# A change to a kernel

A Trainium2 kernel in Tile. Each change is traced through the code before it is run; then its result is given, and at the end why.

## The inputs

From the reference program:

~~~python
D_MODEL = 1024
BATCH = 1
SEQ = 256
DEPTH = 2
GRID_W = 64
MEM_LEN = 256
HEAD_DIM = 64
Q_BLOCK = 128
ROPE_THETA = 10000.0
LN_EPS = 1e-5
RMS_EPS = 1e-6
NA_HEADS = 4
NA_ROWS = 8
NA_COLS = 16
GQA_HEADS = 8
GQA_KV_HEADS = 2
GQA_GROUP = GQA_HEADS // GQA_KV_HEADS
MLA_HEADS = 4
MLA_Q_RANK = 256
MLA_KV_RANK = 128
MLA_NOPE = 64
MLA_ROPE = 32
MLA_V = 64
N_BRANCH = 3
A_WIDTH = NA_HEADS * HEAD_DIM
B_WIDTH = GQA_HEADS * HEAD_DIM
C_WIDTH = MLA_HEADS * MLA_V
IN_SPLITS = (A_WIDTH, A_WIDTH, A_WIDTH,
             B_WIDTH, GQA_KV_HEADS * HEAD_DIM, GQA_KV_HEADS * HEAD_DIM,
             MLA_Q_RANK, MLA_KV_RANK, MLA_ROPE,
             N_BRANCH * D_MODEL)
IN_COLS = sum(IN_SPLITS)
MEM_HEADS = 4
MEM_HEAD_DIM = D_MODEL // MEM_HEADS
D_FF = ((8 * D_MODEL // 3 + 127) // 128) * 128
N_EXPERTS = 8
TOP_K = 2
N_DENSE = (DEPTH + 1) // 2
N_MOE = DEPTH // 2
ALPHA = (2 * DEPTH) ** 0.25
BETA = (8 * DEPTH) ** -0.25
kernel_name = 'hybrid_natten_gqa_mla_moe_encoder'
~~~

The reference program's inputs, by name, type and shape:

~~~text
x: float32 [1, 256, 1024]
mem: float32 [1, 256, 1024]
emb_ln_g: float32 [1024]
emb_ln_b: float32 [1024]
w_in: float32 [2, 1024, 5024]
na_rpb: float32 [2, 4, 15, 31]
gqa_q_norm: float32 [2, 64]
gqa_k_norm: float32 [2, 64]
mla_q_norm: float32 [2, 256]
mla_kv_norm: float32 [2, 128]
mla_w_uq: float32 [2, 256, 384]
mla_w_ukv: float32 [2, 128, 512]
w_proj_a: float32 [2, 256, 1024]
w_proj_b: float32 [2, 512, 1024]
w_proj_c: float32 [2, 256, 1024]
w_out: float32 [2, 1024, 1024]
mem_wq: float32 [2, 1024, 1024]
mem_wkv: float32 [2, 1024, 2048]
mem_wo: float32 [2, 1024, 1024]
ln_g: float32 [2, 3, 1024]
ln_b: float32 [2, 3, 1024]
ffn_w_gu: float32 [1, 1024, 5632]
ffn_w_down: float32 [1, 2816, 1024]
moe_router: float32 [1, 1024, 8]
moe_w_gu: float32 [1, 8, 1024, 5632]
moe_w_down: float32 [1, 8, 2816, 1024]
~~~

## The kernel

This version passes the check below. Parts that the changes do not touch are left out, as marked.

~~~python
from contextlib import ExitStack
import numpy as np
import concourse.bass as bass
import concourse.tile as tile
from concourse import mybir
FT = mybir.dt.float32
FR = mybir.dt.float32r
BF = mybir.dt.bfloat16
I32 = mybir.dt.int32
U32 = mybir.dt.uint32
AF = mybir.ActivationFunctionType
OP = mybir.AluOpType
AX = mybir.AxisListType
PSUM = bass.MemoryType.PSUM
DEPTH, S, D, M = 2, 256, 1024, 256
GRID_W = 64
NA_ROWS, NA_COLS = 8, 16
DFF, E = 2816, 8
ALPHA = float((2 * DEPTH) ** 0.25)
LN_EPS, RMS_EPS = 1e-5, 1e-6
NEG = -1.0e30
CAP = 128
class Pack:
    def __init__(self, name, K, chunks, groups):
        self.name, self.K, self.chunks, self.groups = name, K, chunks, groups
        self.off, o = {}, 0
        for c, (c0, cn) in enumerate(chunks):
            for g, (k0, kn) in enumerate(groups):
                self.off[c, g] = o
                o += 128 * kn * cn
        self.size = o
    def host(self, w, out):
        w3 = w.reshape(self.K // 128, 128, w.shape[1])
        for c, (c0, cn) in enumerate(self.chunks):
            for g, (k0, kn) in enumerate(self.groups):
                o = self.off[c, g]
                out[o:o + 128 * kn * cn].reshape(128, kn, cn)[:] = \
                    w3[k0:k0 + kn, :, c0:c0 + cn].transpose(1, 0, 2)
def cut(a, b, n):
    return [(i, min(n, b - i)) for i in range(a, b, n)]
ALL = [(0, 8)]
IN_ORDER = [(0, 512), (768, 1952), (512, 768), (1952, 5024)]
P_IN = Pack("w_in", D, cut(1024, 1536, 256) + cut(0, 512, 256) + cut(1952, 5024, 256), ALL)
P_TM = Pack("w_tm", D, [(512, 512), (1536, 416)], cut(0, 8, 4))
P_PROJ = Pack("w_proj", D, cut(0, 1024, 256), ALL)
P_OUT = Pack("w_out", D, cut(0, 1024, 512), cut(0, 8, 4))
P_Q = Pack("mem_wq", D, cut(0, 1024, 256), ALL)
P_K = Pack("mem_wk", D, cut(0, 1024, 256), ALL)
P_V = Pack("mem_wv", D, cut(1024, 2048, 512), cut(0, 8, 4))
P_O = Pack("mem_wo", D, cut(0, 1024, 512), cut(0, 8, 4))
P_FU = Pack("ffn_gu", D, [x for j in range(0, DFF, 256) for x in ((j, 256), (DFF + j, 256))], ALL)
GUC = [x for j in range(6) for x in ((j * 512, min(512, DFF - j * 512)),
                                     (DFF + j * 512, min(512, DFF - j * 512)))]
P_GU = Pack("gu", D, GUC, cut(0, 8, 4))
P_FD = Pack("ffn_dn", DFF, cut(0, 1024, 512), [(0, 2)] + cut(2, 22, 4))
P_DN = Pack("dn", DFF, cut(0, 1024, 512), cut(0, 22, 4))
MIX = [P_IN, P_TM, P_PROJ, P_OUT, P_Q, P_K, P_V, P_O]
def _rope(seq, rot):
    t = np.arange(seq)
    row = (t // GRID_W).astype(np.float32)
    col = (t % GRID_W).astype(np.float32)
    n = rot // 4
    inv = (10000.0 ** (-np.arange(n, dtype=np.float32) / np.float32(n))).astype(np.float32)
    ang = np.concatenate([row[:, None] * inv, col[:, None] * inv], axis=-1).astype(np.float32)
    c, s = np.cos(ang), np.sin(ang)
    cc = np.concatenate([c, c], 1).astype(np.float32)
    ss = np.concatenate([-s, s], 1).astype(np.float32)
    return np.ascontiguousarray(np.stack([cc, ss], 1).reshape(2, 128, 2, rot).transpose(1, 0, 2, 3))
def _bias(rpb):
    t = np.arange(S)
    r, c = t // GRID_W, t % GRID_W
    c0 = np.clip(c - NA_COLS // 2, 0, GRID_W - NA_COLS)
    inside = (c[None, :] >= c0[:, None]) & (c[None, :] < c0[:, None] + NA_COLS)
    dr = r[None, :] - r[:, None] + NA_ROWS - 1
    dc = np.clip(c[None, :] - c[:, None] + NA_COLS - 1, 0, 2 * NA_COLS - 2)
    out = np.full((DEPTH, 4, S, S), NEG, np.float32)
    out[:, :, inside] = rpb[:, :, dr[inside], dc[inside]]
    return np.ascontiguousarray(out.reshape(DEPTH, 4, 2, 128, S).transpose(0, 1, 3, 2, 4))
# ... lines 79 to 122 left out
def bcast(ap, off, n):
    return bass.AP(tensor=ap.tensor, offset=ap.offset + off, ap=[[0, 128], [1, n]])
def f32(ap):
    return ap.bitcast(FT)
class K:
    def __init__(self, ctx, tc, I, out):
        self.tc, self.nc, self.I, self.out = tc, tc.nc, I, out
        nc = self.nc
        P = lambda **kw: ctx.enter_context(tc.tile_pool(**kw))
        self.const = P(name="const", bufs=1)
        self.wp = P(name="wp", bufs=3)
        self.hl = None
        self.tp = P(name="tp", bufs=1)
        self.nT = 0
        self.xp = P(name="xp", bufs=2)
        self.sm = P(name="sm", bufs=4)
        self.mm = P(name="mm", bufs=3, space=PSUM)
        self.ps = P(name="ps", bufs=2, space=PSUM)
        c = self.const
        self.idn = c.tile([128, 128], FT, name="idn")
        nc.sync.dma_start(self.idn, I["eye"])
        self.half = c.tile([128, 1], FT, name="half")
        nc.vector.memset(self.half, -0.5)
        self.raws = [(self.wp, "raw")]
        self.cuts = 2
        self.piece = (1024, 6)
        self.base = {}
        o = 0
        for l in range(DEPTH):
            for p in MIX:
                self.base[p.name, l] = o
                o += p.size
    def unit(self, src, base, pk, c, g, blocks=False):
        nc = self.nc
        cn, (k0, kn) = pk.chunks[c][1], pk.groups[g]
        n = kn * cn
        pool, tag = self.raws[0]
        self.raws.append(self.raws.pop(0))
        raw = pool.tile([128, kn, cn], FT, name="raw", tag=tag, bufs=3 if pool is self.wp else 1)
        nc.sync.dma_start(raw.rearrange("p k c -> p (k c)"),
                          bass.AP(tensor=src.tensor, offset=src.offset + base + pk.off[c, g], ap=[[n, 128], [1, n]]))
        kp = kn if blocks else self.piece[0] // cn
        out = []
        for a, b in [(0, c) for c in range(cn // 128)] if blocks else [(k, 0) for k in range(0, kn, kp)]:
            ks = slice(a, min(kn, a + kp))
            cs = slice(b * 128, b * 128 + 128) if blocks else slice(0, cn)
            shape = [128, ks.stop - a, cs.stop - cs.start]
            hi, lo = (self.hl.tile(shape, FR, name=z, tag=z, bufs=self.piece[1]) for z in ("hi", "lo"))
            nc.scalar.activation(hi, raw[:, ks, cs], AF.Copy)
            m = -(-shape[1] // self.cuts)
            for k in range(0, shape[1], m):
                kk = slice(k, min(k + m, shape[1]))
                nc.vector.tensor_tensor(lo[:, kk], raw[:, a:][:, kk, cs], f32(hi[:, kk]), op=OP.subtract)
            out.append((k0 + a, shape[1], hi, lo))
        return out
    def chunk(self, src, base, pk, c, blocks=False):
        return [u for g in range(len(pk.groups)) for u in self.unit(src, base, pk, c, g, blocks)]
    def mix(self, pk, l, c, blocks=False):
        return self.chunk(self.I["wm"], self.base[pk.name, l], pk, c, blocks)
    def mm3(self, out, a, b, first, last, **kw):
        t = self.nc.tensor
        t.matmul(out, a[0], b[0], start=first, stop=False, **kw)
        t.matmul(out, a[0], b[1], start=False, stop=False, **kw)
        t.matmul(out, a[1], b[0], start=False, stop=last, **kw)
    def tm(self, ps, xT, units, t0, KT=8, first=True):
        for k0, kn, hi, lo in units:
            for k in range(kn):
                kk = k0 + k
                self.mm3(ps, [x[:, kk, t0:t0 + 128] for x in xT], (hi[:, k], lo[:, k]),
                         first and kk == 0, kk == KT - 1)
    def fm(self, ps, xT, unit, ks=range(8)):
        k0, kn, hi, lo = unit
        for k in ks:
            self.mm3(ps, (hi[:, k], lo[:, k]), [x[:, k, :] for x in xT], k == ks[0], k == ks[-1])
    def split(self, src, hi, lo, scale=None):
        nc = self.nc
        if scale is None:
            nc.scalar.activation(hi, src, AF.Copy)
            nc.vector.tensor_tensor(lo, src, f32(hi), op=OP.subtract)
        else:
            nc.scalar.activation(hi, src, AF.Copy, scale=scale)
            nc.vector.scalar_tensor_tensor(lo, src, scale, f32(hi), op0=OP.mult, op1=OP.subtract)
    def T8(self, name, move=1):
        self.nT += move
        return [self.tp.tile([128, 8, S], FR, name=name + s, tag=f"T{self.nT % 2}{s}") for s in "hl"]
    def load_ln(self, i):
        gb = self.wp.tile([128, 2, 2, D // 2], FT, name="gb", tag="raw")
        for h in range(2):
            self.nc.sync.dma_start(gb[:, h].rearrange("p a d -> p (a d)"), bcast(self.I["lnv"], (2 * i + h) * D, D))
        return gb
    def rsqrt(self, out, v, n):
        self.nc.gpsimd.tensor_tensor(out, v, self.half.to_broadcast([128, n]), op=OP.pow)
    def stats(self, y, t, i):
        if t == i == 0:
            self.st = [self.sm.tile([128, 2, 6], FT, name="st") for _ in range(2)]
        self.nc.vector.bn_stats(self.st[t][:, i], y[:, t, i * 512:(i + 1) * 512])
    def ln(self, y, t, gb, out, then=None):
        nc = self.nc
        ag = self.sm.tile([128, 2], FT, name="ag")
        nc.vector.bn_aggr(ag, self.st[t])
        rs = self.sm.tile([128, 2], FT, name="rs")
        nc.vector.tensor_scalar(rs[:, 1:2], ag[:, 1:2], LN_EPS, None, op0=OP.add)
        self.rsqrt(rs[:, 0:1], rs[:, 1:2], 1)
        for i in range(2):
            cs = slice(i * 512, i * 512 + 512)
            nc.vector.scalar_tensor_tensor(out[:, t, cs], y[:, t, cs], ag[:, 0:1], gb[:, i, 0],
                                           op0=OP.subtract, op1=OP.mult)
            nc.vector.scalar_tensor_tensor(out[:, t, cs], out[:, t, cs], rs[:, 0:1], gb[:, i, 1],
                                           op0=OP.mult, op1=OP.add)
            if then:
                then(i)
    def ln_all(self, y, i, gb=None):
# ... lines 235 to 237 left out
        for t in range(2):
            def transpose(j):
                p = self.ps.tile([128, 4, 128], FT, name="pt", tag="t")
                for b in range(4):
                    c = (4 * j + b) * 128
                    nc.tensor.transpose(p[:, b, :], y[:, t, c:c + 128], self.idn)
                self.split(p, *(z[:, 4 * j:4 * j + 4, t * 128:(t + 1) * 128] for z in xT))
            self.ln(y, t, gb, y, transpose)
        return xT
    def residual(self, units_of, xT, x):
        for i in range(2):
            u = units_of(i)
            for t in range(2):
                p = self.mm.tile([128, 512], FT, name="pm", tag="mm")
                self.tm(p, xT, u, t * 128)
                self.add(x, t, i, p)
    def add(self, x, t, i, p):
        a = x[:, t, i * 512:i * 512 + 512]
        self.nc.vector.scalar_tensor_tensor(a, a, ALPHA, p, op0=OP.mult, op1=OP.add)
        self.stats(x, t, i)
    def fm_unit(self, xT, u):
        p = self.mm.tile([128, 2, S], FT, name="pm", tag="mm")
        for b in range(2):
            self.fm(p[:, b], xT, u[b])
        return p
    def tm_unit(self, xT, u):
        p = self.mm.tile([128, 2, u[0][2].shape[2]], FT, name="pm", tag="mm")
        for t in range(2):
            self.tm(p[:, t], xT, u, t * 128)
        return p
    def scores(self, qs, ks):
        ps = [self.ps.tile([128, 2, S], FT, name="psc", tag="s") for _ in qs]
        n = len(qs[0])
        for t in range(2):
            for i in range(n):
                for a, b in ((0, 0), (0, 1), (1, 0)):
                    for p, q, k in zip(ps, qs, ks):
                        self.nc.tensor.matmul(p[:, t], q[i][a][:, t * 128:(t + 1) * 128], k[i][b],
                                              start=i + a + b == 0, stop=i == n - 1 and a == 1)
        return ps
    def softmax(self, pool, p, bias):
        nc = self.nc
        nm = self.sm.tile([128, 2], FT, name="nm")
        sm = self.sm.tile([128, 2], FT, name="sums")
        e = pool.tile([128, 2, S], FT, name="e", tag="e", bufs=4 if pool.name.startswith("mx") else 3)
        src = p
        if bias is not None:
            nc.vector.tensor_tensor(e, p, bias, op=OP.add)
            src = e
        nc.vector.tensor_reduce(nm, src, axis=AX.X, op=OP.max, negate=True)
        for t in range(2):
            nc.scalar.activation(e[:, t], src[:, t], AF.Exp, bias=nm[:, t:t + 1], accum_out=sm[:, t:t + 1])
        r = self.sm.tile([128, 2], FT, name="r")
# ... lines 291 to 294 left out
    def turned(self, pool, e):
        nc = self.nc
        pt = self.ps.tile([128, 2, S], FT, name="ptr", tag="t")
        for kt in range(2):
            for t in range(2):
                nc.tensor.transpose(pt[:, kt, t * 128:(t + 1) * 128], e[:, t, kt * 128:(kt + 1) * 128], self.idn)
        eT = [pool.tile([128, 2, S], FR, name="eT" + s, tag="eT" + s, bufs=2)
              for s in "hl"]
        self.split(pt, *eT)
        return eT
    def pair(self, pool, qs, ks, vs, biases, dst):
        ps = self.scores([[q] for q in qs], [[k] for k in ks])
        es = [self.softmax(pool, p, b) for p, b in zip(ps, biases)]
        eTs = [self.turned(pool, e) for e in es]
        o = self.ps.tile([64, 2, S], FT, name="pv", tag="o", bufs=1)
        for i in range(2):
            for kt in range(2):
                self.mm3(o[:, i], [z[:, kt] for z in vs[i]], [z[:, kt] for z in eTs[i]], kt == 0, kt == 1)
            self.split(o[:, i], *(z[i * 64:i * 64 + 64] for z in dst))
    def head_p(self, pool, q, k):
        return self.softmax(pool, self.scores([q], [k])[0], None)
    def head_out(self, pool, e, v, put):
        eT = self.turned(pool, e)
        for j in range(v[0].shape[2] // 128):
            o = self.ps.tile([128, S], FT, name="pv", tag="o", bufs=1)
            for kt in range(2):
                self.mm3(o, [z[:, kt, j * 128:j * 128 + 128] for z in v], [z[:, kt, :] for z in eT],
                         kt == 0, kt == 1)
            put(j, o)
    def rope(self, pool, out, x, tab, H, n):
        nc = self.nc
        h = n // 2
        cb = tab[:, 0, None, :].to_broadcast([128, H, n])
        t = pool.tile([128, H, n], FT, name="rt", tag="e", bufs=4)
        for a, b in ((0, h), (h, 0)):
            nc.vector.tensor_tensor(t[:, :, a:a + h], x[:, :, b:b + h],
                                    tab[:, 1, None, a:a + h].to_broadcast([128, H, h]), op=OP.mult)
        nc.vector.tensor_tensor(out, x, cb, op=OP.mult)
        nc.vector.tensor_tensor(out, out, t, op=OP.add)
    def qk(self, A, name):
        return [A.tile([128, 4, S], FR, name=name + z, tag="qk" + z, bufs=3) for z in "hl"]
    def mixer(self, l, x, xT):
        nc, tc, I = self.nc, self.tc, self.I
        with tc.tile_pool(name=f"mx{l}", bufs=1) as A:
            z2, z3 = (self.tp.tile([128, 2, n], FT, name="z" + s, tag=f"T{(self.nT + 1) % 2}{s}")
# ... lines 340 to 343 left out
            def gate(i, c):
                g = A.tile([128, 2, S], FT, name="g2", bufs=2) if i else gt[:, c]
                nc.scalar.activation(g, self.fm_unit(xT, self.mix(P_IN, l, 4 + 4 * i + c, True)), AF.Tanh, scale=0.5)
                gts[i, c] = g
            av = [A.tile([128, 2, 256], FR, name="av" + s) for s in "hl"]
            cv = [A.tile([128, 2, 4, 64], FR, name="cv" + s) for s in "hl"]
            bv = [A.tile([128, 2, 128], FR, name="bv" + s) for s in "hl"]
            with tc.tile_pool(name=f"mb{l}", bufs=1) as B:
# ... lines 352 to 357 left out
            gt = A.tile([128, 4, 2, S], FT, name="gt")
# ... lines 359 to 374 left out
            for j in range(2):
                bias = []
                for i in range(2):
                    bias.append(A.tile([128, 2, S], FT, name="bias", tag="bias", bufs=2))
# ... lines 379 to 390 left out
    def latent_w(self, l, A, B):
        nc, I = self.nc, self.I
        mg = B.tile([128, 3], FT, name="mg")
        nc.sync.dma_start(mg, I["mg"][l])
        raw = self.wp.tile([128, 2048], FT, name="raw", tag="raw")
# ... lines 396 to 398 left out
        uqs = A.tile([128, 2, 2, 384], FR, name="uqs", tag="gt")
# ... lines 400 to 402 left out
        ukvs = [A.tile([128, 512], FR, name="ukv" + s, tag="g2", bufs=2) for s in "hl"]
        self.split(ukv, *ukvs, scale=mg[:, 2:3])
        return uqs, ukvs
    def latent_in(self, l, xT, z, av):
        u = self.mix(P_TM, l, 1)
        for t in range(2):
            p = self.mm.tile([128, 512], FT, name="pm", tag="mm")
            self.tm(p[:, :416], xT, u, t * 128)
            self.nc.scalar.activation(z[:, t], p[:, :160], AF.Copy)
            self.split(p[:, 160:416], *(v[:, t] for v in av))
    def latent(self, l, z3, cv, uqs, ukvs, A, B):
        nc, I = self.nc, self.I
        tcc = B.tile([128, 2, 2, 32], FT, name="tcc")
        nc.sync.dma_start(tcc, I["rope_c"])
        kr = B.tile([128, 2, 1, 32], FT, name="kr")
        cq, ck = self.qk(A, "cq"), self.qk(A, "ck")
        for t in range(2):
            ts = slice(t * 128, t * 128 + 128)
            ss = self.sm.tile([128, 2], FT, name="ss")
            junk = A.tile([128, 256], FT, name="junk", tag="e", bufs=4)
# ... lines 423 to 426 left out
            rs = self.sm.tile([128, 2], FT, name="rs2")
            self.rsqrt(rs, ss, 2)
            p = self.ps.tile([128, 4, 128], FT, name="pt", tag="t")
            for j in range(3):
                nc.tensor.transpose(p[:, j, :], z3[j // 2][:, t, j % 2 * 128:j % 2 * 128 + 128], self.idn)
            cT = [A.tile([128, 3, 128], FR, name="cT" + s, tag="eT" + s, bufs=2) for s in "hl"]
            self.split(p[:, :3], *cT)
            zq = A.tile([128, 4, 96], FT, name="zq", tag="bias", bufs=2)
            kf = A.tile([128, 4, 96], FT, name="kf", tag="bias", bufs=2)
            p = self.ps.tile([128, 512], FT, name="pu", tag="s")
# ... lines 437 to 439 left out
            p = self.ps.tile([128, 4, 2, 64], FT, name="pu", tag="s")
            self.mm3(p.rearrange("p a b c -> p (a b c)"), [z[:, 2] for z in cT], ukvs, True, True)
            nc.scalar.activation(kf[:, :, :64], p[:, :, 0], AF.Copy, scale=rs[:, 1:2])
            nc.scalar.activation(cv[0][:, t], p[:, :, 1], AF.Copy, scale=rs[:, 1:2])
            nc.vector.scalar_tensor_tensor(cv[1][:, t], p[:, :, 1], rs[:, 1:2], f32(cv[0][:, t]),
                                           op0=OP.mult, op1=OP.subtract)
            self.rope(A, zq[:, :, 64:], zq[:, :, 64:], tcc[:, t], 4, 32)
            self.rope(A, kr[:, t], z3[1][:, t, None, 128:], tcc[:, t], 1, 32)
            nc.vector.tensor_copy(kf[:, :, 64:], kr[:, t].to_broadcast([128, 4, 32]))
            for src, dst in ((zq, cq), (kf, ck)):
                p = self.ps.tile([128, 4, 128], FT, name="pt", tag="t")
# ... lines 451 to 454 left out
    def grouped_in(self, l, xT, z2, bv):
        nc = self.nc
        u = self.mix(P_TM, l, 0)
        for t in range(2):
            p = self.mm.tile([128, 512], FT, name="pm", tag="mm")
            self.tm(p, xT, u, t * 128)
            nc.scalar.activation(z2[:, t, :512], p, AF.Copy)
        p = self.tm_unit(xT, self.mix(P_IN, l, 0))
        nc.scalar.activation(z2[:, :, 512:], p[:, :, :128], AF.Copy)
        self.split(p[:, :, 128:], *bv)
    def grouped(self, l, z2, A, B, between):
        nc, I = self.nc, self.I
        gt = A.tile([128, 2, 4, 64], FT, name="gqk", tag="bias", bufs=2)
# ... lines 468 to 470 left out
        tab = A.tile([128, 2, 2, 2, 64], FT, name="tab", tag="bias", bufs=2)
# ... lines 472 to 476 left out
        bk = [A.tile([128, 1, S], FR, name="bk" + s) for s in "hl"]
        for t in range(2):
            ts = slice(t * 128, t * 128 + 128)
            zt = z2[:, t].rearrange("p (h d) -> p h d", d=64)
            ss = self.sm.tile([128, 10], FT, name="ss10")
            for h0, h1 in ((0, 8), (8, 10)):
                junk = A.tile([128, h1 - h0, 64], FT, name="junk", tag="e", bufs=4)
                nc.scalar.activation(junk, zt[:, h0:h1], AF.Square)
                nc.vector.tensor_reduce(ss[:, h0:h1], junk, axis=AX.X, op=OP.add)
            nc.vector.tensor_scalar(ss[:, :8], ss[:, :8], 64 * RMS_EPS, None, op0=OP.add)
            nc.vector.tensor_scalar(ss[:, 8:], ss[:, 8:], 1.0 / 64, RMS_EPS, op0=OP.mult, op1=OP.add)
            rs = self.sm.tile([128, 10], FT, name="rs10")
            self.rsqrt(rs, ss, 10)
            qp = A.tile([128, 4, 2, 64], FT, name="qp", tag="e", bufs=4)
# ... lines 491 to 497 left out
            p = self.ps.tile([128, 4, 128], FT, name="pt", tag="t")
# ... lines 499 to 501 left out
            p = self.ps.tile([128, 4, 128], FT, name="pt", tag="t")
# ... lines 503 to 507 left out
    def merge(self, l, c, gt, yT, mT, A):
        nc = self.nc
        u = self.mix(P_PROJ, l, c, True)
        m = A.tile([128, 2, S], FT, name="m", tag="e", bufs=4)
        for i, ks in ((0, range(0, 2)), (1, range(4, 8)), (2, range(2, 4))):
            p = self.ps.tile([128, 2, S], FT, name="pp", tag="s")
            for b in range(2):
                self.fm(p[:, b], yT, u[b], ks)
            if i == 0:
                nc.vector.scalar_tensor_tensor(m, gt[i], 1.0, p, op0=OP.add, op1=OP.mult)
            else:
                t = A.tile([128, 2, S], FT, name="mt", tag="e", bufs=4)
                nc.vector.scalar_tensor_tensor(t, gt[i], 1.0, p, op0=OP.add, op1=OP.mult)
                nc.vector.tensor_tensor(m, m, t, op=OP.add)
        self.split(m, *(z[:, 2 * c:2 * c + 2] for z in mT), scale=0.5)
    def mem_in(self, A):
        raw = self.wp.tile([128, 8, M], FT, name="memr", tag="raw")
        self.nc.sync.dma_start(raw, self.I["memT"])
        self.mT = [A.tile([128, 8, M], FR, name="mem" + s) for s in "hl"]
        self.split(raw, *self.mT)
    def mem_keys(self, l, A, between):
        self.kT = [A.tile([128, 8, M], FR, name="mk" + s) for s in "hl"]
        for c in range(4):
            self.mem_k(l, c)
            if c == 0:
                r = between()
        return r
    def mem_k(self, l, c):
        self.split(self.fm_unit(self.mT, self.mix(P_K, l, c, True)), *(z[:, 2 * c:2 * c + 2] for z in self.kT))
    def mem_v(self, l, c):
        u = self.mix(P_V, l, c)
        for t in range(2):
            p = self.mm.tile([128, 512], FT, name="pm", tag="mm")
            self.tm(p, self.mT, u, t * 128)
            self.split(p, *(z[:, t, c * 512:c * 512 + 512] for z in self.v))
    def cross(self, l, x, A, keys):
        self.mem_in(A)
        self.v = [A.tile([128, 2, D], FR, name="mv" + s) for s in "hl"]
        norm = lambda: self.ln_all(x, 1 + 3 * l)
        if keys:
            xT, ahead = self.mem_keys(l, A, norm), 0
        else:
            xT, ahead = norm(), 1
            self.mem_v(l, 0)
# ... lines 552 to 555 left out
        def out(h, e):
            def put(j, o):
                self.split(o, *(z[:, 2 * h + j, :] for z in oT))
            self.head_out(A, e, [z[:, :, h * 256:h * 256 + 256] for z in self.v], put)
        before = None
        for h in range(4):
            e = self.head_p(A, [[z[:, 2 * h + i] for z in qT] for i in range(2)],
                            [[z[:, 2 * h + i] for z in self.kT] for i in range(2)])
            if h in ((0, 2), (1,))[ahead]:
                self.mem_v(l, ahead + ((0, 2), (1,))[ahead].index(h))
            if before:
                out(*before)
            before = (h, e)
        out(*before)
        self.residual(lambda c: self.mix(P_O, l, c), oT, x)
    def ffn(self, x, xT, A):
        nc, I = self.nc, self.I
        if True:
            hT = [A.tile([128, 22, S], FR, name="hT" + s, bufs=1) for s in "hl"]
            for j in range(11):
                sa = A.tile([128, 2, S], FT, name="sa")
                nc.scalar.activation(sa, self.fm_unit(xT, self.chunk(I["wf"], 0, P_FU, 2 * j, True)), AF.Silu)
                h = A.tile([128, 2, S], FT, name="h")
# ... lines 579 to 581 left out
            p = {(t, c): (self.ps if t else self.mm).tile([128, 512], FT, name="pd", tag="s" if t else "mm")
                 for t in range(2) for c in range(2)}
            for g in range(len(P_FD.groups)):
                u = [self.unit(I["wf"], P_FU.size, P_FD, c, g) for c in range(2)]
                for t in range(2):
                    for c in range(2):
                        self.tm(p[t, c], hT, u[c], t * 128, KT=22)
            for t in range(2):
                for c in range(2):
                    self.add(x, t, c, p[t, c])
    def route(self, x, xT, A, B):
        nc, I = self.nc, self.I
        wr = B.tile([128, 8, E], FT, name="wr", tag="hT")
        nc.sync.dma_start(wr, I["wr"])
        wrs = B.tile([128, 8, 2, E], FR, name="wrs", tag="st")
        self.split(wr, wrs[:, :, 0], wrs[:, :, 1])
        ji = B.tile([128, 128], I32, name="ji", tag="hT")
        nc.gpsimd.iota(ji, pattern=[[1, 128]], base=0, channel_multiplier=-1)
        before = B.tile([128, 128], BF, name="before", tag="h")
        nc.vector.tensor_scalar(before, ji, 0.0, None, op0=OP.is_gt)
        ones = B.tile([128, 128], BF, name="ones", tag="st")
        nc.vector.memset(ones, 1.0)
        io = A.tile([128, S], FT, name="io")
        nc.gpsimd.iota(io, pattern=[[1, S]], base=0, channel_multiplier=0, allow_small_or_imprecise_dtypes=True)
        self.io = io
        lt = B.tile([2 * E, S], FT, name="lt", tag="sl", bufs=1)
        sel = A.tile([128, 2, E], BF, name="sel")
        gate = A.tile([128, 2, E], FT, name="gate")
        for t in range(2):
            ts = slice(t * 128, t * 128 + 128)
            p = self.ps.tile([2 * E, 128], FT, name="plt", tag="o", bufs=1)
            for k in range(8):
                for i in range(2):
                    nc.tensor.matmul(p, wrs[:, k].rearrange("p a e -> p (a e)"), xT[i][:, k, ts],
                                     start=k == 0 and i == 0, stop=k == 7 and i == 1)
            nc.vector.tensor_copy(lt[:, ts], p)
            p = self.ps.tile([128, 2, E], FT, name="pr", tag="t")
            nc.tensor.transpose(p.rearrange("p a e -> p (a e)"), lt[:, t * 128:t * 128 + 128], self.idn[:16, :16])
            lg = self.sm.tile([128, 2, E], FT, name="lg")
            nc.vector.tensor_copy(lg[:, 0], p[:, 0])
            nc.vector.tensor_tensor(lg[:, 1], lg[:, 0], p[:, 1], op=OP.add)
            mx = self.sm.tile([128, 8], FT, name="mx")
            ix = self.sm.tile([128, 8], U32, name="ix")
            nc.vector.max(mx, lg[:, 1])
            nc.vector.max_index(ix, mx, lg[:, 1])
            fx = self.sm.tile([128, 8], FT, name="fx")
            nc.vector.tensor_copy(fx, ix)
            w = self.sm.tile([128, 4], FT, name="w")
            nc.vector.tensor_tensor(w[:, 0:1], mx[:, 1:2], mx[:, 0:1], op=OP.subtract)
            nc.scalar.activation(w[:, 1:2], w[:, 0:1], AF.Exp)
            nc.vector.tensor_scalar(w[:, 0:1], w[:, 1:2], 1.0, None, op0=OP.add)
            nc.vector.reciprocal(w[:, 2:3], w[:, 0:1])
            nc.vector.tensor_tensor(w[:, 3:4], w[:, 1:2], w[:, 2:3], op=OP.mult)
            oh = self.sm.tile([128, 2, E], FT, name="oh")
            for i in range(2):
                nc.vector.tensor_scalar(oh[:, i], io[:, :E], fx[:, i:i + 1], None, op0=OP.is_equal)
            nc.vector.tensor_tensor(sel[:, t], oh[:, 0], oh[:, 1], op=OP.add)
            nc.vector.tensor_scalar(gate[:, t], oh[:, 0], w[:, 2:3], None, op0=OP.mult)
            nc.vector.scalar_tensor_tensor(gate[:, t], oh[:, 1], w[:, 3:4], gate[:, t], op0=OP.mult, op1=OP.add)
        pos = A.tile([128, 2, E], FT, name="pos")
        for t in range(2):
            p = self.ps.tile([128, 2, E], FT, name="pr", tag="t")
            if t:
                nc.tensor.matmul(p[:, 0], ones, sel[:, 0], start=True, stop=False)
            nc.tensor.matmul(p[:, 0], before, sel[:, t], start=not t, stop=True)
            nc.vector.scalar_tensor_tensor(pos[:, t], p[:, 0], 1.0, sel[:, t], op0=OP.add, op1=OP.mult)
            nc.vector.tensor_scalar(pos[:, t], pos[:, t], -1.0, None, op0=OP.add)
        p = self.ps.tile([128, 2, E], FT, name="pr", tag="t")
        for t in range(2):
            nc.tensor.matmul(p[:, 0], ones, sel[:, t], start=not t, stop=bool(t))
        cnt = A.tile([128, E], FT, name="cnt")
        nc.vector.tensor_copy(cnt, p[:, 0])
        full = A.tile([128, E], I32, name="full")
        nc.vector.tensor_scalar(full, cnt, CAP / 2, None, op0=OP.is_gt)
        at = A.tile([128, E], I32, name="at")
        wide = A.tile([128, E], FT, name="wide")
        nc.vector.tensor_scalar(wide, cnt, CAP / 2, CAP / 2, op0=OP.is_gt, op1=OP.mult)
        nc.vector.tensor_scalar(at, wide, CAP / 2, None, op0=OP.add)
        self.full, self.at = ([nc.values_load(z[0:1, e:e + 1], engines=[g], min_val=lo, max_val=hi)
                               for e in range(E)]
                              for z, g, lo, hi in ((full, mybir.EngineType.PE, 0, 1),
                                                   (at, mybir.EngineType.DVE, CAP // 2, CAP)))
        most = A.tile([128, 1], FT, name="most")
        nc.vector.tensor_reduce(most, cnt, axis=AX.X, op=OP.max)
        self.over = A.tile([128, 1], I32, name="over")
        nc.vector.tensor_copy(self.over, most)
        pos2 = A.tile([128, 2, E], FT, name="pos2")
        less = A.tile([128, 2, E], FT, name="less")
        nc.vector.tensor_scalar(less[:, 0], cnt, CAP / 2, None, op0=OP.is_le)
        nc.vector.tensor_scalar(less[:, 1], less[:, 0], CAP / 2 + 1, None, op0=OP.mult)
        for t in range(2):
            nc.vector.tensor_tensor(pos2[:, t], pos[:, t], less[:, 0], op=OP.mult)
            nc.vector.tensor_tensor(pos2[:, t], pos2[:, t], less[:, 1], op=OP.add)
            nc.vector.tensor_tensor(pos2[:, t], pos2[:, t], sel[:, t], op=OP.mult)
            nc.vector.tensor_scalar(pos2[:, t], pos2[:, t], -1.0, None, op0=OP.add)
        self.pos2 = pos2
        fold = A.tile([128, E, CAP // 2], FR, name="fold")
# ... lines 679 to 681 left out
        gs = A.tile([128, 2, E, 2], FR, name="gs")
        self.split(gate, gs[:, :, :, 0], gs[:, :, :, 1])
        xs = [A.tile([128, 2, D], FR, name="xs" + s) for s in "hl"]
        for i in range(2):
            cs = slice(i * 512, i * 512 + 512)
            self.split(x[:, :, cs], *(z[:, :, cs] for z in xs))
        return pos, gs, xs
    def experts(self, c, pos, gs, xs, acc, A, early=()):
        down, self.later = None, []
        ahead = self.gather(c, 0, pos, xs, A)
        for e in range(E):
            if e % 2 == 0:
                pair = ahead
            one = dict(pair, c=c, e=e, i=e % 2, xe=pair["xg"][e % 2])
            self.places(c, e)
            for j in range(6):
                if e == 1 and j == 0:
                    self.raws = [z for z in self.raws if z not in early]
                hT = self.up(one, j, A)
                self.cuts = 1
                if down:
                    self.down(*down, gs, acc, A)
                down = (one, j, hT)
                if e % 2 and e < E - 1 and j == 1:
                    ahead = self.gather(c, e + 1, pos, xs, A)
        self.drain()
        self.down(*down, gs, acc, A)
        self.drain()
    def drain(self):
        while self.later:
            self.flush()
    def places(self, c, e):
        self.full_e, self.at_e = (1, CAP) if c else (self.full[e], self.at[e])
    def low(self, n=CAP):
        return slice(CAP, CAP + n) if isinstance(self.at_e, int) else bass.ds(self.at_e, n)
    def stream(self, ps, xs, u, first, last):
        nc = self.nc
        t = nc.tensor
        ks = [(xs(k0 + k), hi[:, k], lo[:, k]) for k0, kn, hi, lo in u for k in range(kn)]
        for n, (x, hi, lo) in enumerate(ks):
            t.matmul(ps, x[:, :CAP], hi, start=first and n == 0, stop=False)
        def third():
            for x, hi, lo in ks:
                t.matmul(ps, x[:, CAP:], hi, start=False, stop=False)
        if isinstance(self.full_e, int):
            third()
        else:
            for arm in self.tc.Switch({mybir.EngineType.PE: self.full_e}, 2):
                if arm:
                    third()
        for n, (x, hi, lo) in enumerate(ks):
            t.matmul(ps, x[:, :CAP], lo, start=False, stop=bool(last) and n == len(ks) - 1)
    def fold(self, ps, n, x, A, d):
        if x["c"]:
            return
        a = A.tile([128, 512], FR, name="low")
        self.put_off(d, lambda: self.nc.scalar.activation(a[64:, :n], ps[64:, :n], AF.Copy))
        self.put_off(d + 1, lambda: self.nc.tensor.matmul(
            ps[:64, :n], self.folds[64:, x["e"]], a[64:, :n], start=False, stop=True, skip_group_check=True))
    def gather(self, c, e, pos, xs, A):
        nc = self.nc
        sl = A.tile([128, 2, 2, CAP], FR, name="sl", bufs=1)
        for t in range(2):
            for i in range(2):
                nc.vector.tensor_scalar(sl[:, t, i], self.io[:, CAP * c:CAP * c + CAP], pos[:, t, e + i:e + i + 1],
                                        None, op0=OP.is_equal)
        xg = []
        for i in range(2):
            xg.append(self.tp.tile([128, 8, 2 * CAP], FR, name="xg", tag=self.xgs[0]))
            self.xgs.append(self.xgs.pop(0))
        p = [None, None]
        for k in range(8):
            for i in range(2):
                if k % 2 == 0:
                    p[i] = self.mm.tile([128, 2, 2 * CAP], FT, name="pg", tag="mm")
                for t in range(2):
                    nc.tensor.matmul(p[i][:, k % 2], xs[i][:, t, k * 128:k * 128 + 128],
                                     sl[:, t].rearrange("p a b -> p (a b)"), start=not t, stop=bool(t))
            if k % 2:
                for i in range(2):
                    cs = slice(i * CAP, i * CAP + CAP)
                    nc.scalar.activation(xg[i][:, k - 1:k + 1, :CAP], p[0][:, :, cs], AF.Copy)
                    self.places(c, e + i)
                    nc.vector.tensor_copy(xg[i][:, k - 1:k + 1, self.low()], p[1][:, :, cs])
        if c == 0:
            s2 = A.tile([128, 2, 2, CAP], FR, name="s2", bufs=1)
            for t in range(2):
                for i in range(2):
                    nc.vector.scalar_tensor_tensor(s2[:, t, i], self.io[:, :CAP], self.pos2[:, t, e + i:e + i + 1],
                                                   sl[:, t, i], op0=OP.is_equal, op1=OP.add)
            sl = s2
        st = A.tile([128, 2, S], FR, name="st")
        p = self.ps.tile([128, 2, S], FT, name="pst", tag="t")
        for i in range(2):
            for t in range(2):
                nc.tensor.transpose(p[:, i, t * 128:t * 128 + 128], f32(sl[:, t, i]), self.idn)
        nc.vector.tensor_copy(st, p)
        return dict(sl=sl, xg=xg, st=st)
    def up(self, x, j, A):
        nc, I = self.nc, self.I
        base = x["e"] * (P_GU.size + P_DN.size)
        n = P_GU.chunks[2 * j][1]
        nb = n // 128
        pg = self.mm.tile([128, 512], FT, name="pm", tag="mm")
        xs = lambda k: x["xe"][:, k]
        pa = self.mm.tile([128, 512], FT, name="pm", tag="mm")
        for p, ch in ((pg, 2 * j + 1), (pa, 2 * j)):
            for g in range(2):
                u = self.unit(I["we"], base, P_GU, ch, g)
                self.flush()
                self.places(x["c"], x["e"])
                self.stream(p[:, :n], xs, u, g == 0, g == 1)
        hT = A.tile([128, 4, 2 * CAP], FR, name="hT")
        h = A.tile([128, 512], FT, name="h")
        def half():
            nc.scalar.activation(h[:, :n], pa[:, :n], AF.Silu)
            nc.vector.tensor_tensor(h[:, :n], h[:, :n], pg[:, :n], op=OP.mult)
        def rest():
            p = self.ps.tile([128, 4, 128], FT, name="pht", tag="t")
            for b in range(nb):
                nc.tensor.transpose(p[:, b], h[:, b * 128:b * 128 + 128], self.idn)
            self.places(x["c"], x["e"])
            hi, half = hT[:, :nb], CAP // 2
            nc.scalar.activation(hi[:, :, :CAP], p[:, :nb], AF.Copy)
            for to, cs in ((slice(3 * half, 2 * CAP), slice(half, CAP)), (self.low(half), slice(0, half))):
                nc.vector.tensor_tensor(hi[:, :, to], p[:, :nb, cs], f32(hi[:, :, cs]), op=OP.subtract)
        self.fold(pg, n, x, A, 1)
        self.fold(pa, n, x, A, 2)
        self.put_off(4, half)
        self.put_off(5, rest)
        return hT
    def put_off(self, n, f):
        self.later.append((n, f))
    def flush(self):
        due = [f for n, f in self.later if n <= 1]
        self.later = [(n - 1, f) for n, f in self.later if n > 1]
        for f in due:
            f()
    def down(self, x, j, hT, gs, acc, A):
        nc, I = self.nc, self.I
        e, i = x["e"], x["i"]
        base = e * (P_GU.size + P_DN.size) + P_GU.size
        if j == 0:
            self.py = [self.ps.tile([128, 512], FT, name="py", tag="s") for _ in range(2)]
        for cc in range(2):
            u = self.unit(I["we"], base, P_DN, cc, j)
            self.flush()
            self.places(x["c"], e)
            self.stream(self.py[cc], lambda kk: hT[:, kk - 4 * j], u, j == 0, j == 5)
        if j == 0:
            p = self.ps.tile([128, 2], FT, name="pgt", tag="t")
            for t in range(2):
                nc.tensor.matmul(p, x["sl"][:, t, i], gs[:, t, e], start=not t, stop=bool(t))
            g2 = self.sm.tile([128, 2], FT, name="g2")
            nc.vector.tensor_copy(g2, p)
            self.g = self.sm.tile([128, 1], FT, name="g1")
            nc.vector.tensor_tensor(self.g, g2[:, 0:1], g2[:, 1:2], op=OP.add)
        if j == 5:
            self.put_off(1, lambda: self.scatter(x["st"], e, acc, A))
    def scatter(self, st, e, acc, A):
        nc = self.nc
        i = e % 2
        if i == 0:
            self.ys = [A.tile([128, 2, D], FR, name="ys" + s, tag="ys" + s, bufs=1) for s in "hl"]
        ys = self.ys
        for cc in range(2):
            self.split(self.py[cc], *(z[:, i, cc * 512:cc * 512 + 512] for z in ys), scale=self.g)
        def add():
            for t in range(2):
                for cc in range(2):
                    p = self.ps.tile([128, 512], FT, name="psct", tag="t")
                    for k in range(2):
                        for z in range(2):
                            nc.tensor.matmul(p, st[:, k, t * 128:t * 128 + 128], ys[z][:, k, cc * 512:cc * 512 + 512],
                                             start=k + z == 0, stop=k + z == 2)
                    a = acc[:, t, cc * 512:cc * 512 + 512]
                    nc.vector.tensor_tensor(a, a, p, op=OP.add)
                    if e == E - 1:
                        self.stats(acc, t, cc)
        if i:
            self.put_off(1, add)
    def finish(self, acc, A, name):
        o = self.tp.tile([128, 2, D], FT, name="o" + name, tag=self.xgs[0])
        gb = self.load_ln(3 * DEPTH)
        for t in range(2):
            def store(i):
                cs = slice(i * 512, i * 512 + 512)
                self.nc.sync.dma_start(self.out[t * 128:(t + 1) * 128, cs], o[:, t, cs])
            self.ln(acc, t, gb, o, store)
    def moe(self, x, xT):
        nc, tc = self.nc, self.tc
        with tc.tile_pool(name="moec", bufs=1) as C, tc.tile_pool(name="hl1", bufs=1) as self.hl:
            self.piece = (2048, 4)
            acc = x
            with tc.tile_pool(name="moe0", bufs=2) as A:
                pos, gs, xs = self.route(x, xT, C, A)
                nc.scalar.activation(acc, x, AF.Copy, scale=ALPHA)
                T = [f"T{(self.nT + i) % 2}{s}" for i in range(2) for s in "hl"]
                self.xgs = T[:3]
                early = [(self.tp, T[2])] + [(A, "ys" + s) for s in "hl"]
                self.raws = [(self.wp, "raw")] * 3 + [(A, f"raw{i}") for i in range(2)] + [(self.tp, T[3])] + early
                self.experts(0, pos, gs, xs, acc, A, early)
                self.raws = [(self.wp, "raw")]
                self.finish(acc, A, "a")
            over = nc.values_load(self.over[0:1, 0:1], min_val=0, max_val=S)
            with tc.If(over > CAP):
                with tc.tile_pool(name="moe1", bufs=2) as A:
                    self.experts(1, pos, gs, xs, acc, A)
                    self.finish(acc, A, "b")
    def run(self):
        nc, tc, I = self.nc, self.tc, self.I
        x = self.xp.tile([128, 2, D], FT, name="x", bufs=1)
# ... lines 894 to 900 left out
        with ExitStack() as ctx:
            self.hl = ctx.enter_context(tc.tile_pool(name="hl", bufs=1))
            for l in range(DEPTH):
                self.mixer(l, x, xT)
                with tc.tile_pool(name=f"cr{l}", bufs=1) as A:
                    self.cross(l, x, A, l == 0)
                if l % 2 == 0:
                    B = ctx.enter_context(tc.tile_pool(name="mk", bufs=1))
                    with tc.tile_pool(name="ff", bufs=2) as A:
                        with tc.tile_pool(name="mt", bufs=1) as C:
                            self.mem_in(C)
                            xT = self.mem_keys(l + 1, B, lambda: self.ln_all(x, 2 + 3 * l))
                        self.ffn(x, xT, A)
                    xT = self.ln_all(x, 3 + 3 * l)
                else:
                    xT = self.ln_all(x, 2 + 3 * l)
                    ctx.close()
                    self.moe(x, xT)
def build(tc, I, out):
    with ExitStack() as ctx:
        K(ctx, tc, I, out).run()
def kernel(**inputs):
    import concourse.bacc as bacc
    from concourse.bass_utils import run_bass_kernel_spmd
    nc = bacc.Bacc("TRN2", target_bir_lowering=False, num_devices=1)
    arrays = {f"in_{k}": v for k, v in lay_out(inputs).items()}
    I = {k[3:]: nc.dram_tensor(k, v.shape, mybir.dt.from_np(v.dtype), kind="ExternalInput").ap()
         for k, v in arrays.items()}
    out = nc.dram_tensor("out", (S, D), FT, kind="ExternalOutput").ap()
    with tile.TileContext(nc) as tc:
        build(tc, I, out)
    r = run_bass_kernel_spmd(nc, [arrays], core_ids=[0])
    return np.asarray(r.results[0]["out"]).reshape(1, S, D)
~~~

## The check

Each version is built for the chip and then run in the instruction-level simulator with its race detector on. The run must end, and the outputs must be finite and agree with the reference within bounds. A version can fail by a data race, a semaphore race, a deadlock, NaN or inf, wrong values, a read of memory that it has not written, or a refusal by the build. The simulator fills memory that was never written with NaN and refuses most reads of bytes that still belong to an earlier tile. Tile gives a tile its slot at its first write; tiles of one tag take their slots in the order in which the code first writes them, while other ready work may be reordered; a deadlock over slots is found when the kernel is built. The race detector takes semaphore waits and drains, with what follows from them, as order. Queue order serves between TensorE's matmuls and transposes, except in the row-tile case below; on another engine it does not order a compute instruction's write after an earlier compute instruction's read, whatever the distance. It also counts as data races, when nothing orders them, two engines on one PSUM bank and 32-partition quadrant, reads included; two matmuls from different row tiles of one tiling mode into one bank and quadrant; and two Pool instructions in which different Q7 cores both read or both write the same 16 partitions, the cores being counted from each operand's start partition. A wait on an engine's compute instruction covers its earlier compute instructions. Most reads of SBUF or PSUM bytes last written under another tensor's name are refused, padding included.

## Change 1, to the kernel above

~~~diff
--- before.py
+++ after.py
@@ -146,6 +146,7 @@
         self.raws = [(self.wp, "raw")]
         self.cuts = 2
         self.piece = (1024, 6)
+        self.behind = {}
         self.base = {}
         o = 0
         for l in range(DEPTH):
@@ -168,11 +169,12 @@
             cs = slice(b * 128, b * 128 + 128) if blocks else slice(0, cn)
             shape = [128, ks.stop - a, cs.stop - cs.start]
             hi, lo = (self.hl.tile(shape, FR, name=z, tag=z, bufs=self.piece[1]) for z in ("hi", "lo"))
-            nc.scalar.activation(hi, raw[:, ks, cs], AF.Copy)
+            self.behind["ACT"] = nc.scalar.activation(hi, raw[:, ks, cs], AF.Copy).ins
             m = -(-shape[1] // self.cuts)
             for k in range(0, shape[1], m):
                 kk = slice(k, min(k + m, shape[1]))
-                nc.vector.tensor_tensor(lo[:, kk], raw[:, a:][:, kk, cs], f32(hi[:, kk]), op=OP.subtract)
+                self.behind["DVE"] = nc.vector.tensor_tensor(lo[:, kk], raw[:, a:][:, kk, cs], f32(hi[:, kk]),
+                                                             op=OP.subtract).ins
             out.append((k0 + a, shape[1], hi, lo))
         return out
     def chunk(self, src, base, pk, c, blocks=False):
@@ -597,7 +599,7 @@
         self.split(wr, wrs[:, :, 0], wrs[:, :, 1])
         ji = B.tile([128, 128], I32, name="ji", tag="hT")
         nc.gpsimd.iota(ji, pattern=[[1, 128]], base=0, channel_multiplier=-1)
-        before = B.tile([128, 128], BF, name="before", tag="h")
+        before = B.tile([128, 128], BF, name="before", tag="h", bufs=1)
         nc.vector.tensor_scalar(before, ji, 0.0, None, op0=OP.is_gt)
         ones = B.tile([128, 128], BF, name="ones", tag="st")
         nc.vector.memset(ones, 1.0)
@@ -708,6 +710,7 @@
         self.down(*down, gs, acc, A)
         self.drain()
     def drain(self):
+        self.behind = {}
         while self.later:
             self.flush()
     def places(self, c, e):
@@ -730,7 +733,8 @@
                 if arm:
                     third()
         for n, (x, hi, lo) in enumerate(ks):
-            t.matmul(ps, x[:, :CAP], lo, start=False, stop=bool(last) and n == len(ks) - 1)
+            i = t.matmul(ps, x[:, :CAP], lo, start=False, stop=bool(last) and n == len(ks) - 1)
+        self.behind["PE"] = i.ins
     def fold(self, ps, n, x, A, d):
         if x["c"]:
             return
@@ -792,14 +796,17 @@
                 self.places(x["c"], x["e"])
                 self.stream(p[:, :n], xs, u, g == 0, g == 1)
         hT = A.tile([128, 4, 2 * CAP], FR, name="hT")
-        h = A.tile([128, 512], FT, name="h")
+        h = A.tile([128, 512], FT, name="h", bufs=1)
+        hold = [None]
         def half():
             nc.scalar.activation(h[:, :n], pa[:, :n], AF.Silu)
             nc.vector.tensor_tensor(h[:, :n], h[:, :n], pg[:, :n], op=OP.mult)
-        def rest():
-            p = self.ps.tile([128, 4, 128], FT, name="pht", tag="t")
+        def turn():
+            p = hold[0] = self.ps.tile([128, 4, 128], FT, name="pht", tag="t")
             for b in range(nb):
                 nc.tensor.transpose(p[:, b], h[:, b * 128:b * 128 + 128], self.idn)
+        def parts():
+            p = hold[0]
             self.places(x["c"], x["e"])
             hi, half = hT[:, :nb], CAP // 2
             nc.scalar.activation(hi[:, :, :CAP], p[:, :nb], AF.Copy)
@@ -808,15 +815,20 @@
         self.fold(pg, n, x, A, 1)
         self.fold(pa, n, x, A, 2)
         self.put_off(4, half)
-        self.put_off(5, rest)
+        self.put_off(5, turn)
+        self.put_off(6, parts)
         return hT
     def put_off(self, n, f):
         self.later.append((n, f))
     def flush(self):
         due = [f for n, f in self.later if n <= 1]
         self.later = [(n - 1, f) for n, f in self.later if n > 1]
-        for f in due:
-            f()
+        with ExitStack() as ctx:
+            for i in self.behind.values() if due else ():
+                ctx.enter_context(self.tc.issue_after(i))
+            for f in due:
+                f()
+        self.behind = {}
     def down(self, x, j, hT, gs, acc, A):
         nc, I = self.nc, self.I
         e, i = x["e"], x["i"]
@@ -837,7 +849,7 @@
             self.g = self.sm.tile([128, 1], FT, name="g1")
             nc.vector.tensor_tensor(self.g, g2[:, 0:1], g2[:, 1:2], op=OP.add)
         if j == 5:
-            self.put_off(1, lambda: self.scatter(x["st"], e, acc, A))
+            self.put_off(2, lambda: self.scatter(x["st"], e, acc, A))
     def scatter(self, st, e, acc, A):
         nc = self.nc
         i = e % 2
@@ -859,7 +871,7 @@
                     if e == E - 1:
                         self.stats(acc, t, cc)
         if i:
-            self.put_off(1, add)
+            self.put_off(2, add)
     def finish(self, acc, A, name):
         o = self.tp.tile([128, 2, D], FT, name="o" + name, tag=self.xgs[0])
         gb = self.load_ln(3 * DEPTH)
@@ -871,7 +883,7 @@
     def moe(self, x, xT):
         nc, tc = self.nc, self.tc
         with tc.tile_pool(name="moec", bufs=1) as C, tc.tile_pool(name="hl1", bufs=1) as self.hl:
-            self.piece = (2048, 4)
+            self.piece = (2048, 3)
             acc = x
             with tc.tile_pool(name="moe0", bufs=2) as A:
                 pos, gs, xs = self.route(x, xT, C, A)
@@ -879,7 +891,7 @@
                 T = [f"T{(self.nT + i) % 2}{s}" for i in range(2) for s in "hl"]
                 self.xgs = T[:3]
                 early = [(self.tp, T[2])] + [(A, "ys" + s) for s in "hl"]
-                self.raws = [(self.wp, "raw")] * 3 + [(A, f"raw{i}") for i in range(2)] + [(self.tp, T[3])] + early
+                self.raws = [(self.wp, "raw")] * 3 + [(A, f"raw{i}") for i in range(4)] + [(self.tp, T[3])] + early
                 self.experts(0, pos, gs, xs, acc, A, early)
                 self.raws = [(self.wp, "raw")]
                 self.finish(acc, A, "a")
~~~

### Trace

1. The hunks in order.
- `__init__`: new dict `self.behind`; no memory.
- `unit`: keeps the handle of the last ACT copy into `hi` and of the last DVE subtract into `lo`; operands unchanged.
- `route`: `before` (tag "h") gets `bufs=1`.
- `drain`: empties `behind` first.
- `stream`: keeps the handle of the last PE matmul on `lo`.
- `up`: `h` gets `bufs=1`; `rest` is split into `turn` (transposes into a PSUM tile of tag "t") and `parts` (PSUM to `hT`), linked by `hold[0]`; delays 5 and 6 in place of 5.
- `flush`: due work runs under `issue_after` for each entry of `behind`, then `behind` is cleared.
- `down` and `scatter`: delays of `scatter` and `add` go from 1 to 2.
- `moe`: `piece` goes from (2048, 4) to (2048, 3), so hi/lo have 3 slots; `raws` gains tags raw2 and raw3.

2. `behind`. Can an edge point at a missing, stale or later instruction? `unit` fills ACT and DVE just before every `self.flush()` in `up` and `down`, and the previous `stream` fills PE. All three were traced before the due functions run, so the edges point backwards. In `stream`, `i` is bound because `ks` has 4 entries (2 groups of 4, or the last down group of 2). Handles left over from `ffn` meet a flush with nothing due, which clears them. `drain` clears at entry, and the last flush of pass 0 clears again, so no handle of pass 0 reaches the `tc.If` body. These are same-engine edges in program order and close no cycle by themselves.

3. Space. A raw tile is [128, 4, 512] fp32, 8 KiB per partition, so raw2 and raw3 add 16 KiB. hi and lo each drop one slot of 4·512·4 = 8 KiB, which frees 16 KiB. `h` drops one slot of 2 KiB. The net is 2 KiB less; no growth to fit.

4. Tag "h" with one slot. `before` is [128, 128] bf16, last read by the `pos` matmuls in `route`, all traced before the first `half`. Successive `h` tiles: written by `half` at count 4, read by `turn` at count 5. The next `half` comes one `up` later, after that read. One slot holds.

5. hi/lo with three slots. With `piece[0] // cn` = 2048 // 512 = 4, one unit gives one hi and one lo; at 256 columns kp = 8 covers kn = 4 as well. Each unit is streamed right after its own flush, so at most the current one and those being prefetched are alive; none is kept across units. No slot cycle appears here.

6. `scatter` at 2 and `add` at 2. For e = 0 `down` j = 5 runs in the e = 1, j = 0 trip, after `up`; it uses two flushes and then queues `scatter`. Trip e = 1, j = 1: `up` flush 1 lowers it to 1, flush 2 runs it. It reads `self.py` and `self.g`, which are replaced only in the `down` j = 0 that follows this `up`. For odd e, `add` queued at flush 2 is lowered at flush 3 and runs at flush 4, with `ys` of that pair. At the end, `drain` loops while `later` is nonempty, so both run before `finish`. The order is right.

7. `turn` and `parts` in the steady state. Take j = 3 of some expert. `up` has made its 4 flushes before `put_off` is called. `down` of j = 2 makes 2 (counts 1, 2). The next `up` makes 4 (counts 3 to 6): `half` at 4, `turn` at 5, `parts` at 6, the last flush of that `up`. Then `down` of j = 3 streams `hT`. The write stands ahead of the read in program order, with one flush to spare. Between `turn` and `parts` lies one `stream` and no other tag "t" tile.

8. The last trip. After e = 7, j = 5, `down` of j = 4 gives counts 1 and 2, `drain` gives 3 to 6, so `parts` has run before the final `down`. Right again.

9. The first trip. Does the margin of step 7 hold when no `down` stands between the first two `up` calls? In `experts`, `down, self.later = None, []`. At e = 0, j = 0: `up` makes 4 flushes on an empty list, then queues fold 1, fold 2, half 4, turn 5, parts 6. `if down:` is false, so no flush follows; `down = (one, 0, hT)`. At e = 0, j = 1: `up` makes 4 flushes: counts 1 to 4. Count 1 runs the first fold copy, counts 2 and 3 the later fold steps, count 4 runs `half`. `turn` now stands at 1 and `parts` at 2. `gather` is not called there (e is even) and would not flush anyway.

10. Then `down(one, 0, hT)`. For cc = 0: `unit`, then `self.flush()` is count 5: `turn` runs, `parts` drops to 1. Next comes `self.stream(self.py[cc], lambda kk: hT[:, kk - 4 * j], ...)`, whose matmuls read `x[:, :CAP]` of `hT[:, 0..3]`. No instruction has written this `hT` yet. Only for cc = 1 does the flush (count 6) run `parts`, whose `nc.scalar.activation(hi[:, :, :CAP], ...)` is the tile's first write. Before the change `rest` stood at 5 and ran in the cc = 0 flush, ahead of the stream; the split moved the write one flush later, past the first reader.

11. Could another line write those bytes first under this name? `hT = A.tile([128, 4, 2 * CAP], FR, name="hT")` is new in `up`; the only writers are in `parts`. The tag-sharing `wr` and `ji` of `route` are other tiles. Could Tile put the read after the later write? Its dependencies follow the traced order, so the later write becomes a write after read, not a source. The read therefore meets a tile without contents. The same happens in pass 1, if reached, since `experts` starts with `down = None` again.

12. Weighing. Steps 2 to 8 close. Steps 9 to 11 give a certain fault on every schedule: the first group of PE matmuls into `py[0]` reads `hT` of expert 0, j = 0 before its first write. A tile takes its slot at the first write, so the read has none of its own data to find; a refusal of the read or NaN from unwritten memory is the form. The forecast is a read of memory that was never written, met while the kernel is built or when the simulator reaches it.

Verdict before the run: it reads memory that it has not written, or goes out of bounds (chance of passing: 3 in 100).

### Result

The version read memory that it had not written, or went out of bounds.

~~~text
RuntimeError: Attempt to read data for sbuf tensor hT_9616 (id: 1185) accessed memory that's potentially conflicting with
  - ji_9157 (line 600, 
~~~

## Trying a fix

Step 10 found it: `hT_9616` is the first `up`'s `hT`, streamed before `parts` writes it. `ji_9157`, at line 600, is the earlier tile of tag "hT" still holding the bytes; the list is cut there. The first trip needs the two flushes that `down` otherwise supplies.

~~~diff
--- before.py
+++ after.py
@@ -704,4 +704,7 @@
                 if down:
                     self.down(*down, gs, acc, A)
+                else:
+                    self.flush()
+                    self.flush()
                 down = (one, j, hT)
                 if e % 2 and e < E - 1 and j == 1:
~~~

The first trip now counts as in the steady state: two flushes after the first `up`, then four in the next, so `half`, `turn` and `parts` run at 4, 5 and 6, before `down` streams `hT`. Pass 1 gets the same. `half` also frees `pg` before the third `mm` slot is exceeded. No space is added. The remaining risk is a slot cycle from the new edges and single `h` slot, hidden until now. Chance of passing: 85 in 100.

The patched version passed the check.

The run confirms that two flushes suffice: `parts` is now traced before the first `down` streams `hT`. That the first trip "needs the two flushes" is too strong: by the count, with one added flush `parts` would run as the sixth, in the cc = 0 flush, still ahead of that stream. The second added flush gives the first trip the steady-state count. Nor was a slot cycle of the unpatched version "hidden until now": its refusal came from the simulator, and a deadlock over slots would have been found earlier, in the build. Only the order that the patch makes was still open. It does not show whether the `tc.If` pass ran, and the version was not run on a chip. The patch cures the fault and keeps every line of the change. It gives up little: in the first trip two rounds of deferred work stand without a new `unit` ahead, the second under an empty `behind`.

## Why change 1 failed

The deciding rule is the check's refusal of a read of bytes that still belong to an earlier tile. Tile takes dependencies from the traced accesses, so a write traced later cannot feed an earlier read. Before the change `rest`, at 5, ran in the cc = 0 flush, just ahead of the stream. By the code, those matmuls would take stale data into expert 0's sums on a chip too.

The trace in hindsight. The forecast before the run was right, and steps 9 and 10 decided it. Step 2 is false in "Handles left over from `ffn` meet a flush with nothing due": the `unit` calls of layer 1's `mixer` and `cross`, and then the first `unit` of `up`, replace those handles before any flush. Nothing is due at that flush, so the slip changes nothing. The result settles the form left open in step 12, "a refusal of the read or NaN from unwritten memory": it was the refusal. The claim about pass 1 in step 11 was not shown by the failure; the patched version's added flushes stand in `experts`, which serves that pass too. Steps 3 and 4 are borne out: this failure came from the simulator, after the build, and the patched version passes with the same slots.

To carry over. When deferred work in a software pipeline is delayed by one more step, count the steps in the first trip too, where the stage that normally supplies some of them has not yet run, and check that the write is still traced before its first reader.
